# A change to a kernel

A Trainium2 kernel in Tile. Each change is traced through the code before it is run; then its result is given, and at the end why.

## The inputs

From the reference program:

~~~python
D_MODEL = 1024
BATCH = 1
SEQ = 512
DEPTH = 1
DEC_BATCH = 8
DEC_SEQ = 8
PAST_LEN = 4096
PAGE_SIZE = 128
N_MEM = 256
CONV_WIDTH = 3
D_CONV = D_MODEL
RWKV_HEAD = 64
RWKV_HEADS = D_MODEL // RWKV_HEAD
D_RWKV = RWKV_HEADS * RWKV_HEAD
DECAY_LORA = 64
ICL_LORA = 64
MEM_HEADS = 4
MEM_HEAD_DIM = D_MODEL // MEM_HEADS
D_MEM = MEM_HEADS * MEM_HEAD_DIM
N_BRANCH = 3
D_SHIFT = 3 * D_RWKV + DECAY_LORA + ICL_LORA
D_IN = 4 * D_CONV + D_SHIFT + D_RWKV + 2 * D_MEM + N_BRANCH * D_MODEL
NORM_EPS = 1e-6
GN_EPS = RWKV_HEAD * 1e-5
kernel_name = 'hybrid_shortconv_rwkv7_memxattn_step'
_first_inputs = setup_inputs
_narrow_inputs = setup_inputs
~~~

The reference program's inputs, by name, type and shape:

~~~text
x_prompt: float32 [1, 512, 1024]
x_sample: float32 [8, 8, 1024]
mem_prompt: float32 [1, 256, 1024]
cache_mem_k: float32 [1, 8, 256, 4, 256]
cache_mem_v: float32 [1, 8, 256, 4, 256]
state_conv: float32 [1, 8, 2, 1024]
state_shift: float32 [1, 8, 3200]
state_wkv: float32 [1, 8, 16, 64, 64]
norm_in: float32 [1, 1024]
w_in: float32 [1, 1024, 13440]
conv_w: float32 [1, 3, 1024]
conv_b: float32 [1, 1024]
shift_mu: float32 [1, 3200]
decay_w0: float32 [1, 1024]
decay_up: float32 [1, 64, 1024]
icl_a0: float32 [1, 1024]
icl_up: float32 [1, 64, 1024]
k_k: float32 [1, 1024]
k_a: float32 [1, 1024]
r_k: float32 [1, 16, 64]
ln_x_g: float32 [1, 1024]
ln_x_b: float32 [1, 1024]
norm_mem: float32 [1, 1024]
w_mem_kv: float32 [1, 1024, 2048]
w_branch: float32 [1, 3, 1024, 1024]
w_out: float32 [1, 1024, 1024]
norm_final: float32 [1024]
~~~

## The kernel

This version passes the check below. Parts that the changes do not touch are left out, as marked.

~~~python
from contextlib import ExitStack
import numpy as np
import concourse.bass as bass
import concourse.tile as tile
from concourse import mybir
from concourse._compat import with_exitstack
F32 = mybir.dt.float32
F32R = mybir.dt.float32r
AF = mybir.ActivationFunctionType
ALU = mybir.AluOpType
# ... lines 11 to 16 stand in the diff
PCOL = {}
_n = 0
for _name, _w in (("norm_in", 8), ("cw0", 8), ("cw1", 8), ("cw2", 8), ("conv_b", 8), ("mu", 25),
# ... lines 20 to 24 left out
CCOL = {}
# ... lines 26 to 30 left out
NCONST = _n
WH, WB, WC, WG, WP, WGR, WQ, WGM, WM = 0, 8, 16, 24, 32, 57, 65, 73, (81, 89, 97)
def v3(t):
    return t.rearrange("p (h t) -> p h t", h=2)
def pr(t):
    return v3(t)[:, :, 0:256]
def sm(t):
    return v3(t)[:, :, 256:288]
def cs(c):
    return slice(c * 64, c * 64 + 64)
def c9(t):
    return t.rearrange("p (c t) -> p c t", t=64)
def f2(t, c):
# ... lines 44 to 50 stand in the diff
    V, S, G, TE, DMA = nc.vector, nc.scalar, nc.gpsimd, nc.tensor, nc.sync
    def tt(e, out, a, b, op):
        e.tensor_tensor(out=out, in0=a, in1=b, op=op)
    def stt(out, a, s, b, op0, op1):
# ... lines 55 to 60 stand in the diff
    drp = ctx.enter_context(tc.tile_pool(name="drp", bufs=2, space=DRAM))
    pm = ctx.enter_context(tc.tile_pool(name="pm", bufs=2, space=PSUM))
    psd = ctx.enter_context(tc.tile_pool(name="psd", bufs=2, space=PSUM))
    pch = ctx.enter_context(tc.tile_pool(name="pch", bufs=1, space=PSUM))
# ... lines 65 to 71 stand in the diff
    def pc(n, j):
        a = PCOL[n][0] + j
        return par[:, a:a + 1]
# ... lines 75 to 77 left out
    ident = cc("ident")
    lora_w = cst.tile([128, 1024], F32, name="lora_w")
    shp = cst.tile([128, 25, 8], F32, name="shp")
    scv = cst.tile([128, 8, 8, 2], F32, name="scv")
    ones = cst.tile([128, 128], F32, name="ones")
    nhalf = cst.tile([128, 16], F32, name="nhalf")
# ... lines 84 to 95 left out
    V.tensor_scalar(kah[:, 8:16], pcs("k_a"), -0.5, 1.0, op0=ALU.mult, op1=ALU.add)
    cvo = cst.tile([128, 8, 18], F32, name="cvo")
# ... lines 98 to 128 stand in the diff
        for k in range(8):
            xn = pool.tile([128, ntok], F32, name="xn", bufs=2)
            stt(xn.rearrange("p (h t) -> p h t", h=nh), tr[:, k, :].rearrange("p (h t) -> p h t", h=nh),
# ... lines 132 to 147 stand in the diff
        h = wp.tile([128, 1024], F32R, name="wh", bufs=2)
        l = wp.tile([128, 1024], F32R, name="wl", bufs=2)
        act(h, w)
        tt(G, l, w, h.bitcast(F32), ALU.subtract)
        return h, l
    def mm(src, rh=None, rl=None, n=HT, nh=2):
        rh, rl = (xh, xl) if rh is None else (rh, rl)
        h, l = wload(src.rearrange("p k f -> p (k f)"))
        ps = pm.tile([128, 2, 512], F32, name="m")
        for k in range(8):
            f = slice(k * 128, k * 128 + 128)
            for i, (a, b) in enumerate(((h, rh), (h, rl), (l, rh))):
# ... lines 160 to 175 stand in the diff
            mu = pc("mu", idx)
            G.memset(E[:, 0:1], 0.0)
            act(E[:, 1:513].rearrange("p (h t) -> p h t", h=2), ps[:, :, 0:256], scale=mu)
            act(Es[:, :, 0:1], shp[:, idx, :].unsqueeze(2), scale=mu)
            for hf in range(2):
                act(Es[:, 4 * hf:4 * hf + 4, 1:9],
                    ps[:, hf, 256:288].rearrange("p (b t) -> p b t", t=8), scale=mu)
            V.tensor_copy(sho[:, idx, 0:1], ps[:, 1, 255:256])
            V.tensor_copy(sho[:, idx, 1:9].rearrange("p (h b) -> p h b", h=2),
                          ps[:, :, 256:288].rearrange("p h (b t) -> p h b t", t=8)[:, :, :, 7])
            om = omm[:, idx:idx + 1]
            stt(out[:, 0:512].rearrange("p (h t) -> p h t", h=2), ps[:, :, 0:256], om, E[:, 0:512].rearrange("p (h t) -> p h t", h=2),
                ALU.mult, ALU.add)
            for hf in range(2):
                stt(out[:, 512 + 32 * hf:544 + 32 * hf].rearrange("p (b t) -> p b t", t=8),
                    ps[:, hf, 256:288].rearrange("p (b t) -> p b t", t=8), om,
                    Es[:, 4 * hf:4 * hf + 4, 0:8], ALU.mult, ALU.add)
        def conv(j):
            U = cvp.tile([128, 514 + 80], F32, name="U")
# ... lines 195 to 204 stand in the diff
                   ps[:, hf, 256:288].rearrange("p (b t) -> p b t", t=8),
                   v3(c)[:, hf, 256:288].rearrange("p (b t) -> p b t", t=8), ALU.mult)
            G.tensor_copy(cvo[:, j, 0:2], U[:, 512:514])
            G.tensor_copy(cvo[:, j, 2:18].rearrange("p (b t) -> p b t", t=2), Us[:, :, 8:10])
            y = yc[:, j, :]
            w = [pc("cw%d" % i, j) for i in range(3)]
            def up(i):
                return U[:, i:i + 512].rearrange("p (h t) -> p h t", h=2)
            def us(i, hf):
                return Us[:, 4 * hf:4 * hf + 4, i:i + 8]
            def ys(hf):
                return v3(y)[:, hf, 256:288].rearrange("p (b t) -> p b t", t=8)
            cb = pc("conv_b", j)
            act(pr(y), up(0), AF.Identity, scale=w[0], bias=cb)
            for hf in range(2):
                act(ys(hf), us(0, hf), AF.Identity, scale=w[0], bias=cb)
            for i in (1, 2):
# ... lines 222 to 237 stand in the diff
            G.memset(t, 0.0)
            sbd.append(t)
        osb = []
        for i in range(2):
            t = rw.tile([128, 5, 2, 64], F32, name="osb%d" % i, bufs=1)
            G.memset(t[64:128, 4], 0.0)
            osb.append(t)
# ... lines 245 to 261 stand in the diff
            D = el.tile([128, T], F32, name="D")
            E1 = el.tile([128, T], F32, name="E1")
            F = el.tile([128, T], F32, name="F")
            R = el.tile([128, T], F32, name="R")
            for hs, n in PARTS:
# ... lines 267 to 272 stand in the diff
            act(C, B, AF.Exp, scale=-CD / 2)
            act(D, B, AF.Exp, scale=CD / 2)
            act(A, A, AF.Exp, scale=-CD / 2)
            for hs, n in PARTS:
# ... lines 277 to 291 stand in the diff
            tt(G, fra[:, :, 0, :], c9(r), c9(C), ALU.mult)
            tt(G, fra[:, :, 1, :], c9(F), c9(A), ALU.mult)
            tt(V, F, F, D, ALU.mult)
            stt(F, B, 1.0, F, ALU.add, ALU.mult)
            tt(V, fkb[:, :, 1, :], c9(F), c9(R), ALU.mult)
# ... lines 297 to 311 stand in the diff
                for g in range(2):
                    z = stile()
                    for i in range(4):
                        c = 4 * g + i
                        TE.matmul(z[:, i * 128:i * 128 + 128], f2(fkb, c)[rows], f2(fra, c)[rows],
# ... lines 317 to 322 stand in the diff
                rows = slice(64 * h, 64 * h + 64)
                z = stile()
                TE.matmul(z[:, 0:128], fks[rows], fas[rows], start=True, stop=True)
                tt(V, msk[:, h, 8, :], z[:, 0:128], cc("mgs"), ALU.mult)
# ... lines 327 to 329 left out
            for bl in range(2):
                q0 = 64 + 32 * bl
                DMA.dma_start(out=scr[18 * bl:18 * bl + 18].rearrange("u s t -> s u t"),
                              in_=mu_[q0:q0 + 32, :, q0:q0 + 32])
# ... lines 334 to 340 stand in the diff
            for j in range(31):
                nm, nk = j // 3 + 1, 31 - j
                tv = tmp[:, 0:nm * nk].rearrange("p (m k) -> p m k", k=nk)
# ... lines 344 to 349 stand in the diff
            for bl in range(2):
# ... lines 351 to 356 stand in the diff
                z = stile()
                for i in range(4):
                    TE.transpose(z[:, i * 128:i * 128 + 128], f2(fkb, 4 * g + i), ident)
                t = rw.tile([128, 4, 128], F32, name="chk%d" % g, bufs=1)
                act(t, z.rearrange("p (c t) -> p c t", c=4))
                chk += [t[:, i, :] for i in range(4)]
                z = stile()
                for i in range(4):
                    TE.transpose(z[0:64, i * 128:i * 128 + 128], v[:, cs(4 * g + i)], ident)
# ... lines 366 to 371 stand in the diff
            t = rw.tile([128, 2, 128], F32, name="chs", bufs=1)
            act(t[:, 0, :], z[:, 0:128])
# ... lines 374 to 380 stand in the diff
            z = stile()
            for u in range(16):
# ... lines 383 to 389 stand in the diff
                TE.matmul(z[64:96, u * 32:u * 32 + 32], t1[96:128, u, :], msk[96:128, h, c, 96:128],
                          start=True, stop=True)
# ... lines 392 to 406 stand in the diff
                al = fra[:, c, 1, :]
                rho = fra[:, c, 0, :]
                cur = sb[:, c % 2, :]
# ... lines 410 to 412 left out
                if withs:
                    TE.matmul(ps[64:128, 0:128], al, cur, start=True, stop=False)
                for h in range(2):
                    TE.matmul(ps[64:128, h * 64:h * 64 + 64], msk[0:64, h, c, 64:128],
                              vu[c][0:64, h * 64:h * 64 + 64], start=not withs, stop=(not withs or h == 1))
# ... lines 418 to 429 stand in the diff
                                  vu[c][:, h * 64:h * 64 + 64], start=True, stop=True)
                    for h in range(2):
                        rows = slice(64 * h, 64 * h + 64)
# ... lines 433 to 442 left out
                for h in range(2):
                    TE.matmul(po[orow, h * 64:h * 64 + 64], msk[:, h, c, 0:64],
                              vu[c][:, h * 64:h * 64 + 64], start=not withs, stop=(not withs or h == 1))
                od = ob[orow, c // 2].rearrange("p h v -> p (h v)")
                if c < 8:
# ... lines 448 to 454 stand in the diff
            z = stile()
            for h in range(2):
                m = rw.tile([128, 8, 64], F32, name="mb", tag="mb", bufs=1)
                tt(V, m, vu[8][:, h * 64:h * 64 + 64].unsqueeze(1).to_broadcast([128, 8, 64]), sel8, ALU.mult)
                TE.matmul(z[64 * h:64 * h + 64, :], chk[8][:, h * 64:h * 64 + 64],
                          m.rearrange("p b v -> p (b v)"), start=True, stop=True)
            tt(V, S0, z, S0, ALU.add)
# ... lines 462 to 468 stand in the diff
            V.tensor_scalar(st[:, 0, :], st[:, 0, :], 1.0 / 64, None, op0=ALU.mult)
            tt(V, of, of, st[:, 0, :].unsqueeze(2).to_broadcast([128, 10, 64]), ALU.subtract)
            sq = rw.tile([128, 10, 64], F32, name="sq", tag="mb", bufs=1)
            act(sq, of, AF.Square)
            V.tensor_reduce(st[:, 1, :], sq, axis=AX.X, op=ALU.add)
# ... lines 474 to 479 stand in the diff
                TE.transpose(z[:, i * 128:i * 128 + 128], sq2[:, i, :], ident)
            gn = el.tile([128, T], F32, name="A")
            act(pr(gn), z.rearrange("p (h t) -> p h t", h=2), AF.Identity, scale=pc("ln_g", p), bias=pc("ln_b", p))
            z = stile()
# ... lines 484 to 495 stand in the diff
    acc = late.tile([128, 8, T], F32, name="acc")
    def split(y):
        yh = late.tile([128, 8, T], F32R, name="yh", tag="yh")
        yl = late.tile([128, 8, T], F32R, name="yl", tag="yl")
        for k in range(8):
            act(yh[:, k, :], y[:, k, :])
            tt(V, yl[:, k, :], y[:, k, :], yh[:, k, :].bitcast(F32), ALU.subtract)
        return yh, yl
# ... lines 504 to 513 stand in the diff
            stt(v3(th), v3(th), 1.0, m3(ps), ALU.add, ALU.mult)
            if merged is None:
                tt(G, acc[:, j, :], acc[:, j, :], th, ALU.add)
            else:
                mgh, mgl = merged
# ... lines 519 to 558 stand in the diff
        wk = actx.enter_context(tc.tile_pool(name="wk", bufs=2, reuse_waits="tile"))
        cache = late.tile([128, 2, 2048], F32, name="cache", tag="yl")
        def softmax(z):
            mx = wk.tile([128, 2, 2], F32, name="mx")
            zz = z.rearrange("p (i m) -> p i m", i=2)
            V.tensor_reduce(mx[:, 0, :], zz, axis=AX.X, op=ALU.max, negate=True)
            pe = wk.tile([128, 2, 256], F32, name="pe")
            for i in range(2):
                act(pe[:, i, :], zz[:, i, :], AF.Exp, bias=mx[:, 0, i:i + 1], accum_out=mx[:, 1, i:i + 1])
            rc = wk.tile([128, 2], F32, name="rc")
# ... lines 569 to 646 stand in the diff
        h = pool.tile([128, 8, 512], F32R, name="woh%d" % n, tag=th_)
        l = pool.tile([128, 8, 512], F32R, name="wol%d" % n, tag=tl_)
# ... lines 649 to 655 left out
    DMA.dma_start(out=res, in_=x_nat[0:512, :].rearrange("(i p) f -> p i f", p=128))
    re2 = keep.tile([128, 4, 1024], F32, name="re2", tag="s2")
    DMA.dma_start(out=re2[0:64, 0, :], in_=x_nat[512:576, :])
    nfb = re2[:, 3, :]
    DMA.dma_start(out=nfb, in_=nfin.partition_broadcast(128))
# ... lines 661 to 663 left out
        ps = pm.tile([128, 2, 512], F32, name="m")
        for hf in range(2):
# ... lines 666 to 674 left out
        act(ot, y, AF.Square, accum_out=fs_[0:n, 0, i:i + 1])
# ... lines 676 to 678 left out
        DMA.dma_start(out=o_y[i * 128:i * 128 + n, :], in_=ot)
def _consts():
    c = np.zeros((128, NCONST), np.float32)
    def put(n, a):
        lo, hi = CCOL[n]
# ... lines 684 to 710 left out
def kernel(**inputs):
    import concourse.bacc as bacc
    from concourse.bass_utils import run_bass_kernel_spmd
    I = {k: np.asarray(v) for k, v in inputs.items()}
    xt = _tok(I["x_prompt"], I["x_sample"])
    mem = I["mem_prompt"][0]
# ... lines 717 to 720 left out
    kc = I["cache_mem_k"][0].reshape(8, 256, 8, 128).transpose(0, 3, 2, 1)
    vc = I["cache_mem_v"][0].reshape(8, 256, 1024)
    sw = I["state_wkv"][0].reshape(8, 8, 2, 64, 64).transpose(1, 2, 4, 0, 3).reshape(8, 128, 512)
    sc = np.transpose(_feat(I["state_conv"][0], 8), (0, 1, 2, 3))
    ss = _feat(I["state_shift"][0], 25)
    cols = [I["norm_in"][0], I["conv_w"][0, 0], I["conv_w"][0, 1], I["conv_w"][0, 2], I["conv_b"][0],
            I["shift_mu"][0], I["decay_w0"][0], I["icl_a0"][0], I["k_k"][0], I["k_a"][0],
            I["r_k"][0].reshape(-1), I["ln_x_g"][0], I["ln_x_b"][0], I["norm_mem"][0]]
# ... lines 729 to 735 stand in the diff
        "w_o": I["w_out"][0].reshape(8, 128, 1024),
        "kc": kc, "vc": vc, "swkv": sw, "sconv": sc, "sshift": ss, "par": par,
        "lora": np.concatenate([I["decay_up"][0], I["icl_up"][0]], axis=0),
# ... lines 739 to 744 left out
    for n in arrays:
        arrays[n] = np.ascontiguousarray(arrays[n])
        args.append(nc.dram_tensor(n + "_in", arrays[n].shape, mybir.dt.from_np(arrays[n].dtype), kind="ExternalInput").ap())
    for n, s in outs.items():
        args.append(nc.dram_tensor(n, s, F32, kind="ExternalOutput").ap())
# ... lines 750 to 752 left out
    R = {n: np.asarray(r[n]).reshape(s) for n, s in outs.items()}
# ... lines 754 to 762 left out
    shp = sh[:, 0].reshape(1, 1, 3200)
# ... lines 764 to 768 left out
~~~

## The check

Each version is built for the chip and then run in the instruction-level simulator with its race detector on. The run must end, and the outputs must be finite and agree with the reference within bounds. A version can fail by a data race, a semaphore race, a deadlock, NaN or inf, wrong values, a read of memory that it has not written, or a refusal by the build. The simulator fills memory that was never written with NaN and refuses most reads of bytes that still belong to an earlier tile. Tile gives a tile its slot at its first write; tiles of one tag take their slots in the order in which the code first writes them, while other ready work may be reordered; a deadlock over slots is found when the kernel is built.

## Change 1, to the kernel above

~~~diff
--- before.py
+++ after.py
@@ -11,6 +11,7 @@
 AX = mybir.AxisListType
 PSUM = bass.MemoryType.PSUM
 DRAM = bass.MemoryType.DRAM
+MANUAL = {mybir.EngineType.PE}
 T = 576
 HT = 288
 CD = float(np.exp(-0.5))
@@ -44,7 +45,7 @@
     return t[:, c].rearrange("p n t -> p (n t)")
 PARTS = ((slice(0, 512), 512), (slice(512, 576), 64))
 @with_exitstack
-def hybrid_step(ctx, tc, x_nat, x_t, mem_nat, mem_t, w_in, w_br, w_mk, w_mv, w_o, kc, vc, swkv,
+def hybrid_step(ctx, tc, x_nat, x_t, mem_t, w_in, w_br, w_mk, w_mv, w_o, kc, vc, swkv,
                 sconv, sshift, par_d, lora_d, nfin, const_d,
                 o_y, o_mk, o_mv, o_conv, o_shift, o_wp, o_ws):
     nc = tc.nc
@@ -55,6 +56,7 @@
         V.scalar_tensor_tensor(out=out, in0=a, scalar=s, in1=b, op0=op0, op1=op1)
     def act(out, in_, f=AF.Copy, **k):
         S.activation(out, in_, f, **k)
+    ctx.enter_context(tc.manual_schedule(engines=MANUAL))
     cst = ctx.enter_context(tc.tile_pool(name="cst", bufs=1))
     wp = ctx.enter_context(tc.tile_pool(name="wp", bufs=2))
     keep = ctx.enter_context(tc.tile_pool(name="keep", bufs=1))
@@ -65,7 +67,7 @@
     con = cst.tile([128, NCONST], F32, name="con")
     par = cst.tile([128, NPAR], F32, name="par")
     DMA.dma_start(out=par, in_=par_d)
-    DMA.dma_start(out=con, in_=const_d)
+    DMA.dma_start(out=con[:, 0:128], in_=const_d[:, 0:128])
     def cc(n):
         a, b = CCOL[n]
         return con[:, a:b]
@@ -98,31 +100,33 @@
     sho = cst.tile([128, 25, 9], F32, name="sho")
     xh = keep.tile([128, 8, T], F32R, name="xh", tag="s1")
     xl = keep.tile([128, 8, T], F32R, name="xl", tag="s2")
-    def norm_t(nat, tr, ntok, gname, hi, lo, pool):
+    def norm_t(tr, ntok, gname, hi, lo, pool):
         nt = (ntok + 127) // 128
-        full = ntok // 128
-        rem = ntok - full * 128
+        sq = pool.tile([128, ntok], F32, name="sq")
+        for k in range(8):
+            t = pool.tile([128, ntok], F32, name="xn", bufs=2)
+            act(sq if k == 0 else t, tr[:, k, :], AF.Square)
+            if k:
+                tt(V, sq, sq, t, ALU.add)
+        z = psd.tile([128, 512], F32, name="s")
         ss = pool.tile([128, nt], F32, name="ss")
-        if rem:
-            V.memset(ss, 1024.0)
         for i in range(nt):
-            n = 128 if i < full else rem
-            jk = pm.tile([128, 1024], F32, name="m")
-            act(jk[:n], nat[:n, i, :], AF.Square, accum_out=ss[:n, i:i + 1])
-        V.tensor_scalar(ss, ss, 1.0 / 1024, 1e-6, op0=ALU.mult, op1=ALU.add)
+            n = min(128, ntok - i * 128)
+            TE.matmul(z[0:n, i:i + 1], sq[:, i * 128:i * 128 + n], ones[:, 0:1], start=True, stop=True)
+            V.tensor_scalar(ss[0:n, i:i + 1], z[0:n, i:i + 1], 1.0 / 1024, 1e-6, op0=ALU.mult, op1=ALU.add)
         rs = pool.tile([128, nt], F32, name="rs")
-        tt(G, rs, ss, nhalf[:, :nt], ALU.pow)
         bc = pm.tile([128, 2, 512], F32, name="m")
         half = HT if ntok == T else ntok
         for i in range(nt):
-            n = 128 if i < full else rem
-            dg = pool.tile([128, 128], F32, name="dg")
-            V.tensor_scalar(dg, ident, rs[:, i:i + 1], None, op0=ALU.mult)
+            n = min(128, ntok - i * 128)
+            tt(G, rs[0:n, i:i + 1], ss[0:n, i:i + 1], nhalf[0:n, 0:1], ALU.pow)
+            dg = pool.tile([128, 128], F32, name="dg", bufs=2)
+            V.tensor_scalar(dg[0:n], ident[0:n], rs[0:n, i:i + 1], None, op0=ALU.mult)
             t0 = i * 128
             while t0 < i * 128 + n:
                 h = t0 // half
                 t1 = min(i * 128 + n, (h + 1) * half)
-                TE.matmul(bc[:, h, t0 - h * half:t1 - h * half], ones[:n], dg[:n, t0 - i * 128:t1 - i * 128],
+                TE.matmul(bc[:, h, t0 - h * half:t1 - h * half], ones[0:n], dg[0:n, t0 - i * 128:t1 - i * 128],
                           start=True, stop=True)
                 t0 = t1
         nh = ntok // half
@@ -132,16 +136,6 @@
                 pc(gname, k), bc[:, 0:nh, 0:half], ALU.mult, ALU.mult)
             act(hi[:, k, :], xn)
             tt(V, lo[:, k, :], xn, hi[:, k, :].bitcast(F32), ALU.subtract)
-    with tc.tile_pool(name="xi", bufs=1) as xi:
-        nat = xi.tile([128, 5, 1024], F32, name="nat")
-        tr = xi.tile([128, 8, T], F32, name="tr")
-        DMA.dma_start(out=nat[:, 0:4, :], in_=x_nat[0:512, :].rearrange("(i p) f -> p i f", p=128))
-        DMA.dma_start(out=nat[0:64, 4, :], in_=x_nat[512:576, :])
-        DMA.dma_start(out=tr, in_=x_t)
-        norm_t(nat, tr, T, "norm_in", xh, xl, xi)
-    DMA.dma_start(out=lora_w, in_=lora_d)
-    DMA.dma_start(out=shp, in_=sshift)
-    DMA.dma_start(out=scv, in_=sconv)
     def wload(src):
         w = wp.tile([128, 1024], F32, name="w", bufs=2)
         DMA.dma_start(out=w, in_=src)
@@ -160,16 +154,79 @@
                 for hf in range(nh):
                     TE.matmul(ps[:, hf, :n], a[:, f], b[:, k, hf * n:hf * n + n],
                               start=(k == 0 and i == 0), stop=(k == 7 and i == 2))
+            yield
         return ps
     def m3(ps):
         return ps[:, :, 0:HT]
+    class Lane:
+        def __init__(self):
+            self.q, self.cur, self.wait = [], None, 0
+        def busy(self):
+            return self.cur is not None or bool(self.q)
+        def step(self):
+            if self.wait > 0:
+                self.wait -= 1
+                return
+            if self.cur is None:
+                if not self.q:
+                    return
+                self.cur = self.q.pop(0)
+            try:
+                self.wait = next(self.cur) or 0
+            except StopIteration:
+                self.cur, self.wait = None, 0
+    chain_lane, prep_lane = Lane(), Lane()
+    lanes = [chain_lane, prep_lane]
+    def drive(main):
+        for _ in main:
+            for ln in lanes:
+                ln.step()
+    with tc.tile_pool(name="xi", bufs=1) as xi:
+        mtr = xi.tile([128, 8, 256], F32, name="mtr")
+        DMA.dma_start(out=mtr[:, 0:4], in_=mem_t[:, 0:4])
+        DMA.dma_start(out=mtr[:, 4:8], in_=mem_t[:, 4:8])
+        DMA.dma_start(out=con[:, 128:NCONST], in_=const_d[:, 128:NCONST])
+        tr = xi.tile([128, 8, T], F32, name="tr")
+        mh = xi.tile([128, 8, 256], F32R, name="mh")
+        ml = xi.tile([128, 8, 256], F32R, name="ml")
+        def kv():
+            norm_t(mtr, 256, "norm_mem", mh, ml, xi)
+            for j in range(8):
+                ps = yield from mm(w_mk[j], mh, ml, 256, 1)
+                st = xi.tile([128, 256], F32, name="kst", bufs=2)
+                act(st, ps[:, 0, 0:256])
+                DMA.dma_start(out=o_mk[j], in_=st)
+                if j == 0:
+                    for k in range(4):
+                        DMA.dma_start(out=tr[:, 2 * k:2 * k + 2], in_=x_t[:, 2 * k:2 * k + 2])
+                if j == 5:
+                    norm_t(tr, T, "norm_in", xh, xl, xi)
+            pv = [pm.tile([128, 2, 512], F32, name="m") for _ in range(2)]
+            for k in range(8):
+                h, l = wload(w_mv[k])
+                for t in range(2):
+                    ts = slice(t * 128, t * 128 + 128)
+                    for n in range(2):
+                        ns = slice(n * 512, n * 512 + 512)
+                        for i, (a, b) in enumerate(((mh, h), (mh, l), (ml, h))):
+                            TE.matmul(pv[t][:, n, :], a[:, k, ts], b[:, ns],
+                                      start=(k == 0 and i == 0), stop=(k == 7 and i == 2))
+                    yield
+            for t in range(2):
+                st = xi.tile([128, 1024], F32, name="vst")
+                act(st.rearrange("p (n f) -> p n f", n=2), pv[t])
+                DMA.dma_start(out=o_mv[t * 128:t * 128 + 128, :], in_=st)
+        drive(kv())
+    DMA.dma_start(out=lora_w, in_=lora_d)
+    DMA.dma_start(out=shp, in_=sshift)
+    DMA.dma_start(out=scv, in_=sconv)
     yc = keep.tile([128, 8, T], F32, name="yc", tag="s3")
     orw = keep.tile([128, 8, T], F32, name="orw", tag="s4")
     with ExitStack() as rctx:
-        shf = rctx.enter_context(tc.tile_pool(name="shf", bufs=2))
-        el = rctx.enter_context(tc.tile_pool(name="el", bufs=1))
-        rw = rctx.enter_context(tc.tile_pool(name="rw", bufs=2))
-        cvp = rctx.enter_context(tc.tile_pool(name="cvp", bufs=1))
+        shf = rctx.enter_context(tc.tile_pool(name="shf", bufs=2, reuse_waits="tile"))
+        el = rctx.enter_context(tc.tile_pool(name="el", bufs=1, reuse_waits="tile"))
+        rw = rctx.enter_context(tc.tile_pool(name="rw", bufs=2, reuse_waits="tile"))
+        cvp = rctx.enter_context(tc.tile_pool(name="cvp", bufs=1, reuse_waits="tile"))
         def shift(ps, idx, out):
             E = shf.tile([128, 513 + 72], F32, name="E")
             Es = E[:, 513:585].rearrange("p (b t) -> p b t", t=9)
@@ -195,10 +252,11 @@
             Us = U[:, 514:594].rearrange("p (b t) -> p b t", t=10)
             G.memset(U[:, 0:2], 0.0)
             G.tensor_copy(Us[:, :, 0:2], scv[:, j])
-            ps = mm(w_in[WC + j])
+            ps = yield from mm(w_in[WC + j])
             c = cvp.tile([128, T], F32, name="c")
             act(v3(c), m3(ps))
-            ps = mm(w_in[WH + j])
+            yield "tile"
+            ps = yield from mm(w_in[WH + j])
             tt(V, U[:, 2:514].rearrange("p (h t) -> p h t", h=2), ps[:, :, 0:256], pr(c), ALU.mult)
             for hf in range(2):
                 tt(V, Us[:, 4 * hf:4 * hf + 4, 2:10],
@@ -222,16 +280,21 @@
                 stt(pr(y), up(i), w[i], pr(y), ALU.mult, ALU.add)
                 for hf in range(2):
                     stt(ys(hf), us(i, hf), w[i], ys(hf), ALU.mult, ALU.add)
-            ps = mm(w_in[WB + j])
+            yield "tile"
+            ps = yield from mm(w_in[WB + j])
             stt(v3(y), m3(ps), 0.5, v3(y), ALU.mult, ALU.mult)
-            ps = mm(w_in[WG + j])
+            yield "tile"
+            ps = yield from mm(w_in[WG + j])
             th = cvp.tile([128, T], F32, name="c")
             act(v3(th), m3(ps), AF.Tanh, scale=0.5)
             stt(v3(th), v3(th), 1.0, m3(ps), ALU.add, ALU.mult)
             tt(G, y, y, th, ALU.mult)
+            yield "tile"
         lor = rw.tile([128, T], F32, name="lor", bufs=1)
-        shift(mm(w_in[WP + 24]), 24, lor)
-        act(lor[0:64], lor[0:64], AF.Tanh)
+        def lora():
+            ps = yield from mm(w_in[WP + 24])
+            shift(ps, 24, lor)
+            act(lor[0:64], lor[0:64], AF.Tanh)
         sbd = []
         for i in range(2):
             t = rw.tile([128, 2, 128], F32, name="sbd%d" % i, bufs=1)
@@ -245,17 +308,17 @@
         sel8 = cc("sel").unsqueeze(2).to_broadcast([128, 8, 64])
         def stile():
             return psd.tile([128, 512], F32, name="s")
-        def pair(p):
+        want = [0]
+        def rkv(p):
+            out = []
+            for i in range(3):
+                ps = yield from mm(w_in[WP + 8 * i + p])
+                t = el.tile([128, T], F32, name="rkv"[i])
+                shift(ps, 8 * i + p, t)
+                out.append(t)
+            prep_lane.q.append(prep(p, *out))
+        def prep(p, r, k, v):
             fs = slice(p * 128, p * 128 + 128)
-            S0 = rw.tile([128, 512], F32, name="S0", bufs=1)
-            DMA.dma_start(out=S0, in_=swkv[p])
-            r = el.tile([128, T], F32, name="r")
-            k = el.tile([128, T], F32, name="k")
-            v = el.tile([128, T], F32, name="v")
-            shift(mm(w_in[WP + p]), p, r)
-            shift(mm(w_in[WP + 8 + p]), 8 + p, k)
-            shift(mm(w_in[WP + 16 + p]), 16 + p, v)
-            yield
             A = el.tile([128, T], F32, name="A")
             B = el.tile([128, T], F32, name="B")
             C = el.tile([128, T], F32, name="C")
@@ -267,6 +330,7 @@
                 z = stile()
                 TE.matmul(z[:, :n], lora_w[0:64, fs], lor[0:64, hs], start=True, stop=True)
                 act(A[:, hs], z[:, :n], AF.Tanh, scale=0.5, bias=w0h[:, p:p + 1])
+            yield 1
             V.tensor_scalar(A, A, 1.0, None, op0=ALU.add)
             V.tensor_tensor_scan(out=B, data0=cc("rst"), data1=A, initial=0.0, op0=ALU.mult, op1=ALU.add)
             tt(G, A, B, A, ALU.subtract)
@@ -277,15 +341,20 @@
                 z = stile()
                 TE.matmul(z[:, :n], lora_w[64:128, fs], lor[64:128, hs], start=True, stop=True)
                 act(B[:, hs], z[:, :n], AF.Tanh, scale=0.5, bias=w0h[:, 8 + p:9 + p])
+            yield 1
             act(E1, B, AF.Identity, scale=kah[:, p:p + 1], bias=kah[:, 8 + p:9 + p])
             act(R, k, AF.Square, scale=pc("k_k", p))
             act(F, k, scale=pc("k_k", p))
             tt(V, E1, E1, k, ALU.mult)
+            yield 2
             for hs, n in PARTS:
                 z = stile()
                 TE.matmul(z[:, :n], cc("blk"), R[:, hs], start=True, stop=True)
                 act(k[:, hs], z[:, :n], AF.Identity, scale=2.0, bias=eps_d)
-            V.reciprocal(R, k)
+            yield 1
+            for i in range(4):
+                V.reciprocal(R[:, 144 * i:144 * i + 144], k[:, 144 * i:144 * i + 144])
+                yield 0
             fkb = rw.tile([128, 9, 2, 64], F32, name="fkb", bufs=1)
             fra = rw.tile([128, 9, 2, 64], F32, name="fra", bufs=2)
             tt(V, fkb[:, :, 0, :], c9(E1), c9(D), ALU.mult)
@@ -297,15 +366,17 @@
             pcl = rw.tile([128, 16], F32, name="pcl")
             G.tensor_copy(pcl[:, 0:8], C[:, 0:512].rearrange("p (c t) -> p c t", t=64)[:, :, 63])
             G.tensor_copy(pcl[:, 8:16], C[:, 512:576].rearrange("p (c t) -> p c t", t=8)[:, :, 7])
+            yield 4
             tt(G, E1, E1, r, ALU.mult)
             rkb = rw.tile([128, 128], F32, name="rkb", bufs=1)
             V.tensor_scalar(rkb, cc("blk"), pc("r_k", p), None, op0=ALU.mult)
+            yield 2
             for (hs, n), od in zip(PARTS, (pr(orw[:, p, :]), sm(orw[:, p, :]))):
                 z = stile()
                 TE.matmul(z[:, :n], rkb, E1[:, hs], start=True, stop=True)
                 tt(V, od, z[:, :n].rearrange("p (h t) -> p h t", h=2),
                    v[:, hs].rearrange("p (h t) -> p h t", h=2), ALU.mult)
-            yield
+            yield 1
             msk = rw.tile([128, 2, 9, 128], F32, name="msk")
             for h in range(2):
                 rows = slice(64 * h, 64 * h + 64)
@@ -317,6 +388,7 @@
                                   start=True, stop=True)
                     tt(V, msk[:, h, 4 * g:4 * g + 4, :], z.rearrange("p (c t) -> p c t", c=4),
                        cc("mgp").unsqueeze(1).to_broadcast([128, 4, 128]), ALU.mult)
+                    yield 0
             fks = f2(fkb, 8)
             fas = f2(fra, 8)
             for h in range(2):
@@ -334,7 +406,8 @@
             nin = rw.tile([108, 32, 32], F32, name="nin", bufs=1)
             for q in range(3):
                 DMA.dma_start(out=nin[36 * q:36 * q + 36], in_=scr)
-            yield
+            want[0] = p + 1
+            yield 6
             Z = rw.tile([108, 11, 32], F32, name="Z", bufs=1)
             tmp = rw.tile([108, 11 * 32], F32, name="tmp", bufs=1)
             G.tensor_copy(Z, cc("init")[0:108].rearrange("p (m k) -> p m k", k=32))
@@ -344,6 +417,8 @@
                 tt(V, tv, Z[:, 0:nm, j:j + 1].to_broadcast([108, nm, nk]),
                    nin[:, j:j + 1, j + 1:32].to_broadcast([108, nm, nk]), ALU.mult)
                 tt(V, Z[:, 0:nm, j + 1:32], Z[:, 0:nm, j + 1:32], tv, ALU.subtract)
+                if j % 2:
+                    yield 0
             sq3 = sco.rearrange("u (m q) k -> q u m k", q=3)
             for q in range(3):
                 DMA.dma_start(out=sq3[q], in_=Z[36 * q:36 * q + 36])
@@ -351,6 +426,7 @@
                 q0 = 64 + 32 * bl
                 DMA.dma_start(out=mu_[q0:q0 + 32, :, q0:q0 + 32],
                               in_=sco[18 * bl:18 * bl + 18, 0:32, :].rearrange("u s t -> s u t"))
+            yield 6
             chk = []
             vu = []
             for g in range(2):
@@ -366,6 +442,7 @@
                 t = rw.tile([128, 4, 128], F32, name="vu%d" % g, bufs=1)
                 act(t[0:64], z[0:64].rearrange("p (c t) -> p c t", c=4))
                 vu += [t[:, i, :] for i in range(4)]
+                yield 1
             z = stile()
             TE.transpose(z[:, 0:128], fks, ident)
             TE.transpose(z[0:64, 128:256], v[:, 512:576], ident)
@@ -374,7 +451,7 @@
             act(t[0:64, 1, :], z[0:64, 128:256])
             chk.append(t[:, 0, :])
             vu.append(t[:, 1, :])
-            yield
+            yield 1
             t1 = rw.tile([128, 16, 32], F32, name="t1", bufs=1)
             for h in range(2):
                 V.transpose(t1[64:96, 8 * h:8 * h + 8, :], msk[64:96, h, 0:8, 64:96])
@@ -383,7 +460,9 @@
                 h, c = u // 8, u % 8
                 TE.matmul(z[96:128, u * 32:u * 32 + 32], msk[64:96, h, c, 96:128], t1[64:96, u, :],
                           start=True, stop=True)
+            yield 0
             act(t1[96:128], z[96:128].rearrange("p (u t) -> p u t", u=16))
+            yield 1
             z = stile()
             for u in range(16):
                 h, c = u // 8, u % 8
@@ -392,15 +471,21 @@
             for h in range(2):
                 V.tensor_copy(msk[64:96, h, 0:8, 96:128],
                               z[64:96, h * 256:h * 256 + 256].rearrange("p (u t) -> p u t", u=8))
-            yield
+            chain_lane.q.append(chain(p, msk, fra, chk, vu, pcl))
+        def chain(p, msk, fra, chk, vu, pcl):
+            fas = f2(fra, 8)
+            S0 = rw.tile([128, 512], F32, name="S0", bufs=1)
+            DMA.dma_start(out=S0, in_=swkv[p])
+            yield 1
             sp = rw.tile([128, 2, 64], F32, name="sp", bufs=1)
-            for h in range(2):
-                rows = slice(64 * h, 64 * h + 64)
-                z = stile()
-                TE.matmul(z, fas[rows], S0[rows], start=True, stop=True)
-                m = rw.tile([128, 8, 64], F32, name="mb", tag="mb", bufs=1)
-                tt(V, m, z.rearrange("p (b v) -> p b v", b=8), sel8, ALU.mult)
-                V.tensor_reduce(sp[:, h, :], m.rearrange("p b v -> p v b"), axis=AX.X, op=ALU.add)
+            def sample_s0():
+                for h in range(2):
+                    rows = slice(64 * h, 64 * h + 64)
+                    z = stile()
+                    TE.matmul(z, fas[rows], S0[rows], start=True, stop=True)
+                    m = rw.tile([128, 8, 64], F32, name="mb", tag="mb", bufs=1)
+                    tt(V, m, z.rearrange("p (b v) -> p b v", b=8), sel8, ALU.mult)
+                    V.tensor_reduce(sp[:, h, :], m.rearrange("p b v -> p v b"), axis=AX.X, op=ALU.add)
             sb = sbd[p % 2]
             ob = osb[p % 2]
             for c in list(range(8)) + [8]:
@@ -418,12 +503,16 @@
                 y = rw.tile([128, 128], F32, name="y")
                 if c < 8:
                     V.tensor_copy(y[64:128], ps[64:128, 0:128])
+                    if c == 2:
+                        sample_s0()
                 else:
                     tt(V, y[64:128], ps[64:128, 0:128], sp[64:128].rearrange("p h v -> p (h v)"), ALU.add)
+                yield 0
                 for h in range(2):
                     TE.matmul(ps[64:128, 128 + h * 64:192 + h * 64], msk[64:128, h, c, 64:128],
                               y[64:128, h * 64:h * 64 + 64], start=True, stop=True)
                 act(vu[c][64:128], ps[64:128, 128:256])
+                yield 0
                 if c < 8:
                     for h in range(2):
                         TE.matmul(ps[64 * h:64 * h + 64, 256:320], chk[c][:, h * 64:h * 64 + 64],
@@ -448,7 +537,7 @@
                     act(od, po[orow, 0:128])
                 else:
                     tt(V, od, po[orow, 0:128], sp[0:64].rearrange("p h v -> p (h v)"), ALU.add)
-                yield
+                yield 0
             for h in range(2):
                 rows = slice(64 * h, 64 * h + 64)
                 DMA.dma_start(out=o_wp[p, rows, :], in_=sb[rows, 0, h * 64:h * 64 + 64])
@@ -462,7 +551,7 @@
             tt(G, S0.rearrange("p (b v) -> p b v", b=8), S0.rearrange("p (b v) -> p b v", b=8),
                pcl[:, 8:16].unsqueeze(2).to_broadcast([128, 8, 64]), ALU.mult)
             DMA.dma_start(out=o_ws[p], in_=S0)
-            yield
+            yield 0
             of = ob.rearrange("p c h v -> p (c h) v")
             st = rw.tile([128, 3, 10], F32, name="st", bufs=1)
             V.tensor_reduce(st[:, 0, :], of, axis=AX.X, op=ALU.add)
@@ -474,6 +563,7 @@
             V.tensor_scalar(st[:, 1, :], st[:, 1, :], 1.0 / 64, 64e-5, op0=ALU.mult, op1=ALU.add)
             tt(G, st[:, 2, :], st[:, 1, :], nhalf[:, 0:10], ALU.pow)
             tt(V, sq, of, st[:, 2, :].unsqueeze(2).to_broadcast([128, 10, 64]), ALU.mult)
+            yield 8
             sq2 = sq.rearrange("p (c h) v -> p c (h v)", h=2)
             z = stile()
             for i in range(4):
@@ -484,12 +574,27 @@
             TE.transpose(z[:, 0:64], sq2[0:64, 4, :], ident[0:64, 0:64])
             act(sm(gn), z[:, 0:64].rearrange("p (h t) -> p h t", h=2), AF.Identity, scale=pc("ln_g", p), bias=pc("ln_b", p))
             tt(G, orw[:, p, :], orw[:, p, :], gn, ALU.add)
-        def run(g):
-            for _ in g:
-                pass
-        for p in range(8):
-            run(pair(p))
-            conv(p)
+        def rwkv_main():
+            yield from lora()
+            p = 0
+            cg = (x for j in range(8) for x in conv(j))
+            more = True
+            while True:
+                if p < 8 and want[0] >= p:
+                    yield from rkv(p)
+                    p += 1
+                elif more:
+                    more = False
+                    for x in cg:
+                        if x == "tile":
+                            more = True
+                            break
+                        yield
+                elif prep_lane.busy() or chain_lane.busy() or p < 8:
+                    yield
+                else:
+                    return
+        drive(rwkv_main())
     DMA.dma_start(out=o_conv, in_=cvo)
     DMA.dma_start(out=o_shift, in_=sho)
     late = ctx.enter_context(tc.tile_pool(name="late", bufs=1, reuse_waits="tile"))
@@ -504,10 +609,10 @@
     def branch(i, y, first=False, merged=None):
         yh, yl = split(y)
         for j in range(8):
-            ps = mm(w_in[WM[i] + j])
+            ps = yield from mm(w_in[WM[i] + j])
             th = late.tile([128, T], F32, name="bth", bufs=2)
             act(v3(th), m3(ps), AF.Tanh, scale=0.5)
-            ps = mm(w_br[8 * i + j], yh, yl)
+            ps = yield from mm(w_br[8 * i + j], yh, yl)
             if first:
                 stt(v3(acc[:, j, :]), v3(th), 1.0, m3(ps), ALU.add, ALU.mult)
                 continue
@@ -519,40 +624,18 @@
                 tt(V, th, acc[:, j, :], th, ALU.add)
                 act(mgh[:, j, :], th, scale=0.5)
                 stt(mgl[:, j, :], th, 0.5, mgh[:, j, :].bitcast(F32), ALU.mult, ALU.subtract)
-    branch(0, yc, first=True)
+    drive(branch(0, yc, first=True))
     kv = late.tile([128, 2, 2048], F32, name="kv", tag="yh")
     kt = kv[:, 0, :].rearrange("p (j m) -> p j m", j=8)
     vt = kv[:, 1, :].rearrange("p (i f) -> p i f", i=2)
-    mx_ = keep.tile([128, 2, 2048], F32, name="memx", tag="s3")
-    mnat = mx_[:, 0, :].rearrange("p (i f) -> p i f", i=2)
-    mtr = mx_[:, 1, :].rearrange("p (k t) -> p k t", k=8)
-    with tc.tile_pool(name="mi", bufs=1) as mi:
-        mh = mi.tile([128, 8, 256], F32R, name="mh")
-        ml = mi.tile([128, 8, 256], F32R, name="ml")
-        DMA.dma_start(out=mnat, in_=mem_nat.rearrange("(i p) f -> p i f", p=128))
-        DMA.dma_start(out=mtr, in_=mem_t)
-        norm_t(mnat, mtr, 256, "norm_mem", mh, ml, mi)
+    DMA.dma_start(out=kt, in_=o_mk.rearrange("j p m -> p j m"))
+    DMA.dma_start(out=vt, in_=o_mv.rearrange("(i p) f -> p i f", p=128))
+    q = keep.tile([128, 8, T], F32, name="q", tag="s3")
+    def queries():
         for j in range(8):
-            ps = mm(w_mk[j], mh, ml, 256, 1)
-            act(kt[:, j, :], ps[:, 0, 0:256])
-            DMA.dma_start(out=o_mk[j], in_=kt[:, j, :])
-        pv = [pm.tile([128, 2, 512], F32, name="m") for _ in range(2)]
-        for k in range(8):
-            h, l = wload(w_mv[k])
-            for t in range(2):
-                ts = slice(t * 128, t * 128 + 128)
-                for n in range(2):
-                    ns = slice(n * 512, n * 512 + 512)
-                    for i, (a, b) in enumerate(((mh, h), (mh, l), (ml, h))):
-                        TE.matmul(pv[t][:, n, :], a[:, k, ts], b[:, ns],
-                                  start=(k == 0 and i == 0), stop=(k == 7 and i == 2))
-        for t in range(2):
-            act(vt[:, t, :].rearrange("p (n f) -> p n f", n=2), pv[t])
-        DMA.dma_start(out=o_mv.rearrange("(i p) f -> p i f", p=128), in_=vt)
-    q = keep.tile([128, 8, T], F32, name="q", tag="s3")
-    for j in range(8):
-        ps = mm(w_in[WQ + j])
-        act(v3(q[:, j, :]), m3(ps), scale=1.0 / 16)
+            ps = yield from mm(w_in[WQ + j])
+            act(v3(q[:, j, :]), m3(ps), scale=1.0 / 16)
+    drive(queries())
     def stile():
         return psd.tile([128, 512], F32, name="s")
     with ExitStack() as actx:
@@ -569,78 +652,97 @@
             V.reciprocal(rc, mx[:, 1, :])
             tt(V, pe, pe, rc.unsqueeze(2).to_broadcast([128, 2, 256]), ALU.mult)
             return pe
-        qb = wk.tile([128, 8, 8, 32], F32, name="qb", bufs=1)
-        G.memset(qb, 0.0)
+        def attend():
+            qb = wk.tile([128, 8, 8, 32], F32, name="qb", bufs=1)
+            G.memset(qb, 0.0)
+            for j in range(8):
+                h = j // 2
+                for s in range(2):
+                    V.tensor_copy(qb[:, j, 4 * s:4 * s + 4, h * 8:h * 8 + 8],
+                                  sm(q[:, j, :])[:, s].rearrange("p (b t) -> p b t", t=8))
+            for h in range(4):
+                ptt = wk.tile([128, 2, 4, 128], F32, name="ptt", bufs=1)
+                for g in range(2):
+                    z = stile()
+                    for i in range(2):
+                        for d in range(2):
+                            o = g * HT + i * 128
+                            TE.matmul(z[:, i * 256:i * 256 + 256], q[:, 2 * h + d, o:o + 128], kt[:, 2 * h + d, :],
+                                      start=(d == 0), stop=(d == 1))
+                    yield 0
+                    pe = softmax(z)
+                    yield 3
+                    z = stile()
+                    for i in range(2):
+                        for mt in range(2):
+                            TE.transpose(z[:, (mt * 2 + i) * 128:(mt * 2 + i) * 128 + 128],
+                                         pe[:, i, mt * 128:mt * 128 + 128], ident)
+                    act(ptt[:, :, 2 * g:2 * g + 2, :], z.rearrange("p (m i t) -> p m i t", m=2, i=2))
+                    yield 0
+                for d in range(2):
+                    z = stile()
+                    for mt in range(2):
+                        f0 = (2 * h + d) * 128
+                        TE.matmul(z, vt[:, mt, f0:f0 + 128], ptt[:, mt].rearrange("p i t -> p (i t)"),
+                                  start=(mt == 0), stop=(mt == 1))
+                    act(pr(q[:, 2 * h + d, :]), z.rearrange("p (h t) -> p h t", h=2))
+                    yield 0
+            zs = stile()
+            for b in range(8):
+                kb = cache[:, b % 2, :].rearrange("p (j m) -> p j m", j=8)
+                DMA.dma_start(out=kb, in_=kc[b])
+                g, r0 = b // 4, (b % 4) * 32
+                for j in range(8):
+                    TE.matmul(zs[r0:r0 + 32, g * 256:g * 256 + 256], qb[:, j, b, :], kb[:, j, :],
+                              start=(j == 0), stop=(j == 7))
+                yield 0
+            pe = softmax(zs)
+            yield 4
+            pst = wk.tile([128, 2, 2, 128], F32, name="pst", bufs=1)
+            z = stile()
+            for g in range(2):
+                for mt in range(2):
+                    TE.transpose(z[:, (mt * 2 + g) * 128:(mt * 2 + g) * 128 + 128],
+                                 pe[:, g, mt * 128:mt * 128 + 128], ident)
+            act(pst, z.rearrange("p (m g t) -> p m g t", m=2, g=2))
+            zo = stile()
+            for b in range(8):
+                vb = cache[:, b % 2, :].rearrange("p (i f) -> p i f", i=2)
+                DMA.dma_start(out=vb, in_=vc[b].rearrange("(i p) f -> p i f", p=128))
+                for j in range(8):
+                    col = (b % 4) * 32 + (j // 2) * 8
+                    for mt in range(2):
+                        TE.matmul(zo[:, j * 64 + b * 8:j * 64 + b * 8 + 8], vb[:, mt, j * 128:j * 128 + 128],
+                                  pst[:, mt, b // 4, col:col + 8], start=(mt == 0), stop=(mt == 1))
+                yield 0
+            for hf in range(2):
+                act(q.rearrange("p j (h t) -> p j h t", h=2)[:, :, hf, 256:288],
+                    zo.rearrange("p (j h t) -> p j h t", j=8, h=2)[:, :, hf, :])
+        sg = wk.tile([128, 8, T], F32, name="sg", bufs=1)
+        def gmem():
+            for j in range(8):
+                ps = yield from mm(w_in[WGM + j])
+                act(v3(sg[:, j, :]), m3(ps), AF.Tanh, scale=0.5)
+                stt(v3(sg[:, j, :]), v3(sg[:, j, :]), 1.0, m3(ps), ALU.add, ALU.mult)
+            while chain_lane.busy():
+                yield
+        chain_lane.q.append(attend())
+        drive(gmem())
         for j in range(8):
-            h = j // 2
-            for s in range(2):
-                V.tensor_copy(qb[:, j, 4 * s:4 * s + 4, h * 8:h * 8 + 8],
-                              sm(q[:, j, :])[:, s].rearrange("p (b t) -> p b t", t=8))
-        for h in range(4):
-            ptt = wk.tile([128, 2, 4, 128], F32, name="ptt", bufs=1)
-            for g in range(2):
-                z = stile()
-                for i in range(2):
-                    for d in range(2):
-                        o = g * HT + i * 128
-                        TE.matmul(z[:, i * 256:i * 256 + 256], q[:, 2 * h + d, o:o + 128], kt[:, 2 * h + d, :],
-                                  start=(d == 0), stop=(d == 1))
-                pe = softmax(z)
-                z = stile()
-                for i in range(2):
-                    for mt in range(2):
-                        TE.transpose(z[:, (mt * 2 + i) * 128:(mt * 2 + i) * 128 + 128],
-                                     pe[:, i, mt * 128:mt * 128 + 128], ident)
-                act(ptt[:, :, 2 * g:2 * g + 2, :], z.rearrange("p (m i t) -> p m i t", m=2, i=2))
-            for d in range(2):
-                z = stile()
-                for mt in range(2):
-                    f0 = (2 * h + d) * 128
-                    TE.matmul(z, vt[:, mt, f0:f0 + 128], ptt[:, mt].rearrange("p i t -> p (i t)"),
-                              start=(mt == 0), stop=(mt == 1))
-                act(pr(q[:, 2 * h + d, :]), z.rearrange("p (h t) -> p h t", h=2))
-        zs = stile()
-        for b in range(8):
-            kb = cache[:, b % 2, :].rearrange("p (j m) -> p j m", j=8)
-            DMA.dma_start(out=kb, in_=kc[b])
-            g, r0 = b // 4, (b % 4) * 32
-            for j in range(8):
-                TE.matmul(zs[r0:r0 + 32, g * 256:g * 256 + 256], qb[:, j, b, :], kb[:, j, :],
-                          start=(j == 0), stop=(j == 7))
-        pe = softmax(zs)
-        pst = wk.tile([128, 2, 2, 128], F32, name="pst", bufs=1)
-        z = stile()
-        for g in range(2):
-            for mt in range(2):
-                TE.transpose(z[:, (mt * 2 + g) * 128:(mt * 2 + g) * 128 + 128],
-                             pe[:, g, mt * 128:mt * 128 + 128], ident)
-        act(pst, z.rearrange("p (m g t) -> p m g t", m=2, g=2))
-        zo = stile()
-        for b in range(8):
-            vb = cache[:, b % 2, :].rearrange("p (i f) -> p i f", i=2)
-            DMA.dma_start(out=vb, in_=vc[b].rearrange("(i p) f -> p i f", p=128))
-            for j in range(8):
-                col = (b % 4) * 32 + (j // 2) * 8
-                for mt in range(2):
-                    TE.matmul(zo[:, j * 64 + b * 8:j * 64 + b * 8 + 8], vb[:, mt, j * 128:j * 128 + 128],
-                              pst[:, mt, b // 4, col:col + 8], start=(mt == 0), stop=(mt == 1))
-        for hf in range(2):
-            act(q.rearrange("p j (h t) -> p j h t", h=2)[:, :, hf, 256:288],
-                zo.rearrange("p (j h t) -> p j h t", j=8, h=2)[:, :, hf, :])
+            stt(q[:, j, :], sg[:, j, :], 0.5, q[:, j, :], ALU.mult, ALU.mult)
     def gate(w, y):
         for j in range(8):
-            ps = mm(w_in[w + j])
+            ps = yield from mm(w_in[w + j])
             th = late.tile([128, T], F32, name="bth", bufs=2)
             act(v3(th), m3(ps), AF.Tanh, scale=0.5)
             stt(v3(th), v3(th), 1.0, m3(ps), ALU.add, ALU.mult)
             stt(y[:, j, :], th, 0.5, y[:, j, :], ALU.mult, ALU.mult)
-    gate(WGM, q)
-    branch(2, q)
-    gate(WGR, orw)
+    drive(branch(2, q))
+    drive(gate(WGR, orw))
     fin = ctx.enter_context(tc.tile_pool(name="fin", bufs=1, reuse_waits="tile"))
     mgh = fin.tile([128, 8, T], F32R, name="mgh")
     mgl = fin.tile([128, 8, T], F32R, name="mgl")
-    branch(1, orw, merged=(mgh, mgl))
+    drive(branch(1, orw, merged=(mgh, mgl)))
     wo = []
     for n in range(2):
         pool, th_, tl_ = ((keep, "s3", "s4"), (late, "yh", "yl"))[n]
@@ -729,7 +831,7 @@
     par = np.concatenate([c.reshape(-1, 128).T for c in cols], axis=1)
     arrays = {
         "x_nat": xt, "x_t": xt.T.reshape(8, 128, T).transpose(1, 0, 2),
-        "mem_nat": mem, "mem_t": mem.T.reshape(8, 128, 256).transpose(1, 0, 2),
+        "mem_t": mem.T.reshape(8, 128, 256).transpose(1, 0, 2),
         "w_in": tiles(I["w_in"][0]),
         "w_br": np.concatenate([tiles(I["w_branch"][0, i]) for i in range(3)], axis=0),
         "w_mk": tiles(wkv[:, :1024]), "w_mv": wkv[:, 1024:].reshape(8, 128, 1024),
~~~

### Trace

1. Inventory, in diff order.
- `MANUAL` and `manual_schedule(engines=MANUAL)`: PE keeps code order.
- `mem_nat` leaves the signature and `arrays`.
- `con` loads as `[0:128]`, then `[128:NCONST]`.
- `norm_t` sums squares over features with matmuls into a psd tile "s", with partial `rs` and `dg` rows.
- `mm` becomes a generator. `Lane` and `drive` are new.
- Pool xi now holds the memory K/V work, with `kst` and `vst`.
- Pools shf, el, rw and cvp get `reuse_waits="tile"`.
- `conv`, `lora`, `rkv`, `prep` and `chain` interleave. `S0` moves to `chain`, `sample_s0` to c==2, and the reciprocal is cut in four.
- `kt` and `vt` are read back from `o_mk` and `o_mv`.
- `attend` runs beside `gmem`. `sg` is new in wk.

2. `norm_t` values. `sq` is the sum over k of `tr[:, k, :]` squared. `TE.matmul(z[0:n, i:i+1], sq[:, i*128:...], ones[:, 0:1])` adds the 128 partitions, so 1024 features are summed per token. For T=576, i=0..3 has n=128 and i=4 has n=64. Every `start=True` clears bits in the bank but not data, and each column is one complete matmul, so earlier columns survive. VectorE reads `z` and TensorE writes the next column in one bank, which Tile orders. `rs[0:n]`, `dg[0:n]` and `ones[0:n]` all stop at 64 on the last trip, so nothing unwritten is read. For i=2 the range splits 256..288 and 288..384. The memory case has half=256 and nh=1, giving `bc[:, 0, 0:256]`. Values agree.

3. Constants. `ident` is read in `norm_t`, after both `con` DMAs in code. The printed uses between them read `par`; lines 75-77 and 84-95 are left out.

4. PSUM in `kv()`. pm has two slots. `norm_t` at j==5 takes `bc` after the j==5 `ps` was copied by `act`. `pv` takes both slots after the j==7 copy. No lane holds work, so nothing waits in a cycle. The name `kv` is rebound only after `drive(kv())`.

5. Lane ticks. A `yield w` resumes w+1 ticks later. With `prep` starting at 0: B matmul 2, E1 4, `blk` 7, reciprocals 9-12, `fkb`/`fra` 13, `rkb` 18, orw 21, masks 23-26, `want` 27, the j loop 34-49, v transposes 56, 58, 60, t1 62-63, end 65. `chain` starts at 66, c begins at 68+3c, c=8 ends at 94, then come 95, 96 and, after `yield 8`, 105. The next `prep` starts at 66, so the period is 66.

6. Can `gn = el.tile(..., name="A")` in `chain` collide with the next `prep`'s A? Two psd tiles would wait for A's slot. If that happened between relative ticks 1 and 7, `prep` might have to wait for its `blk` tile. `gn` is emitted at 105-66 = relative 39, and A's last reader, `tt(G, fra[:, :, 1, :], c9(F), c9(A), ...)`, is at 13. The window is missed for every p, since `rkv` always finishes before the next start (step 7).

7. Is v with bufs=1 overwritten early? `rkv(p+1)` starts after the current 8-tick piece. For p=0, pieces fill 0..31, `rkv` 32..55, and the new v's shift is emitted at 56, ahead of the old v's transposes at 56, 58, 60. The new tile must wait for the old tile's release. Its `ps` holds one pm slot meanwhile. PE reaches the transposes after part of a conv piece in the other slot, so no cycle forms.
Middle trip p=2 (start 132): `want` 159, `rkv` 160..183, shift 184, transposes 188, 190, 192. The next piece's first matmul at 192 precedes the last transpose on PE. It needs a pm slot, and the conv3 WB piece gave one back through `stt(v3(y), m3(ps), ...)`, which does not need v. Slots come from a free pool, so PE moves on.
For p=6 (start 396): the 32 conv pieces have run out, `rkv` fills 424..447, and no matmul stands before the transposes at 452.

8. Other shared tags. `chk`, `vu` and `chs` have bufs=1, and the next writes are at relative 56 or later while `chain` ends at 39. `fra`, `msk` and `pcl` have two slots, for p and p+1. Tag mb and `S0` are used only by `chain`. The t1 psd tile spans one yield at relative 62, when `chain` is idle. `sample_s0` runs at c==2, `sp` is read at c==8, and `S0` is updated later at 95. Each value is written before its read.

9. Generator flow. `break` does not close `cg`, since the name holds it. `want[0] >= p` with p=1 is false until `want` is 1. The final `yield` branch ends when both lanes empty, and p reaches 8 because `prep(6)` sets 7.

10. Readback. `o_mk[j]` is written from `kst`, then `kt` reads it. The Trainium skill's page "DMA: Bandwidth & Descriptors" states that a shared queue does not order such DMAs, so a completion wait is needed. Does one exist? `kst` and `vst` lie within roughly 57 KiB of xi, freed for the larger pools shf, el and rw. Writers of those bytes must wait for the output DMAs that read them. Those writers feed the RWKV work, and `kv` takes tag "yh" only after branch 0's matmuls. That orders the readback through completed transfers, apart from any tracking of DRAM itself. Exact placement is not printed, so some doubt stays. The layouts `j p m -> p j m` and `(i p) f -> p i f` match the writes.

11. `attend` and `gmem`. `attend` uses psd and `gmem` uses pm. `zs` is held over eight yields with nobody else taking psd. Then z takes the other slot, and `zo` follows the release of `zs`. `gmem` spins until the lane is empty, so `stt(q[:, j, :], sg[:, j, :], 0.5, ...)` follows all of `attend`. The product equals the old gate's.

12. Space with `sg`, in bytes. keep 4*18432=73728; wp 24576; late 3*18432+4608=59904; wk 8192+4096+4096+2048+18432+128=36992. cst, from visible names, is about 14112. The sum is 209312 against about 208 KiB usable. wk exceeds the already fitting `mgh` and `mgl` of fin (36864) by only 128. It fits.

13. Weighing. No certain fault was found. The riskiest access is the `o_mk`/`o_mv` readback, closed by the reuse of the `kst`/`vst` bytes and the late slot of `kv` from tag "yh". Next is the v slot wait under fixed PE order, closed by the free pm slot. The forecast is a pass, with a race or a slot deadlock as the remaining risks.

Verdict before the run: it passes the check (chance of passing: 76 in 100).

### Result

The version passed the check.

## Why change 1 passed

A near version read memory that it had not written, or went out of bounds:

~~~text
RuntimeError: Attempt to read data for sbuf tensor par_78 (id: 7) accessed memory that's uninitialized
~~~

From that version to this one:

~~~diff
--- before.py
+++ after.py
@@ -67,4 +67,6 @@
     con = cst.tile([128, NCONST], F32, name="con")
     par = cst.tile([128, NPAR], F32, name="par")
+    DMA.dma_start(out=par, in_=par_d)
+    DMA.dma_start(out=con[:, 0:128], in_=const_d[:, 0:128])
     def cc(n):
         a, b = CCOL[n]
@@ -184,6 +186,5 @@
         DMA.dma_start(out=mtr[:, 0:4], in_=mem_t[:, 0:4])
         DMA.dma_start(out=mtr[:, 4:8], in_=mem_t[:, 4:8])
-        DMA.dma_start(out=par, in_=par_d)
-        DMA.dma_start(out=con, in_=const_d)
+        DMA.dma_start(out=con[:, 128:NCONST], in_=const_d[:, 128:NCONST])
         tr = xi.tile([128, 8, T], F32, name="tr")
         mh = xi.tile([128, 8, 256], F32R, name="mh")
~~~

The easiest place to break is the order between the constant loads and their first readers. In this version `DMA.dma_start(out=par, in_=par_d)` and `DMA.dma_start(out=con[:, 0:128], in_=const_d[:, 0:128])` stand directly after the two tiles are allocated. A printed early reader of `par` is `V.tensor_scalar(kah[:, 8:16], pcs("k_a"), -0.5, 1.0, ...)`, which comes in code before the `xi` pool.

The near version loaded `par` and all of `con` only inside `xi`, after that reader. Tile tracks dependencies from accesses in code order, so a write that comes later in code cannot feed an earlier read. The run stopped with "sbuf tensor par_78 ... accessed memory that's uninitialized". The message names the tensor but not the reader; likely it is one of the setup instructions such as the `kah` line.

The remaining slice, `con[:, 128:NCONST]`, is loaded before `norm_t`, and the printed readers of masks, `rst`, `blk`, `sel` and `init` come after it. Whether `ident` lies in columns 0 to 127 is not printed, but either slice precedes `norm_t`. The rule, no read before a write in code order, comes from the message.

The trace in hindsight. The forecast was right. Step 3 touches the deciding place but only in passing: it notes that the uses between the two `con` DMAs read `par`, and never says that the `par` load standing before them is what protects the kernel. It rested partly on left-out lines. Step 13 ranks the `o_mk`/`o_mv` readback as the riskiest access instead.

Step 7 gives its ticks without showing how the pieces line up, but a recount from the code agrees with them. `rkv(2)` ends at 119, the next pieces start at 120, 128, 136, 144 and 152, and `want` is set at 159, so `rkv(3)` takes 160..183. The recount also finds the 32 conv pieces used up at 399, before `rkv(7)` takes 424..447. 

The pass settles the simulator's view of the readback, and the build's view of the `v` slot and the space sum. It settles nothing about the chip.

To carry over. When constant loads are moved or split, find the first reader of each tile in code order, setup arithmetic included, and check that the load of those columns stands before it.
